# A change to a kernel

A Trainium2 kernel in Tile. Each change is traced through the code before it is run; then its result is given, and at the end why.

## The inputs

From the reference program:

~~~python
D_MODEL = 1024
BATCH = 1
SEQ = 512
DEPTH = 2
HEAD_DIM = 64
SB_HEADS = 8
SB_WIDTH = SB_HEADS * HEAD_DIM
NSA_HEADS = 8
NSA_KV_HEADS = 2
NSA_GROUP = NSA_HEADS // NSA_KV_HEADS
NSA_WIDTH = NSA_HEADS * HEAD_DIM
NSA_KV_WIDTH = NSA_KV_HEADS * HEAD_DIM
NSA_BRANCHES = 3
CMP_LEN = 32
CMP_STRIDE = 16
CMP_HIDDEN = 256
SEL_BLOCK = 64
SEL_TOP_N = 8
WINDOW = 512
Q_BLOCK = 128
ROPE_THETA = 10000.0
NORM_EPS = 1e-6
FORCED_BONUS = 1e4
NEG_INF = -1e30
IN_SPLITS = (SB_WIDTH, SB_WIDTH, SB_WIDTH, SB_WIDTH,
             NSA_WIDTH,
             NSA_KV_WIDTH, NSA_KV_WIDTH,
             NSA_KV_WIDTH, NSA_KV_WIDTH,
             NSA_KV_WIDTH, NSA_KV_WIDTH,
             NSA_BRANCHES * NSA_HEADS,
             NSA_WIDTH,
             D_MODEL, D_MODEL)
N_IN = 4 * SB_WIDTH + NSA_WIDTH + 6 * NSA_KV_WIDTH + NSA_BRANCHES * NSA_HEADS + NSA_WIDTH + 2 * D_MODEL
kernel_name = 'hybrid_stickbreak_nsa_block'
_drawn_inputs = setup_inputs
def setup_inputs(seed: int = 0) -> dict:
    key = jax.random.key(seed)
    ks = jax.random.split(key, 14)
    f32 = jnp.float32
    x = jax.random.normal(ks[0], (BATCH, SEQ, D_MODEL), f32)
    offsets = jax.random.randint(ks[1], (BATCH, 1), 0, SEQ, dtype=jnp.int32)
    positions = (jnp.arange(SEQ, dtype=jnp.int32)[None, :] + offsets).astype(jnp.int32)
    norm_g = 1.0 + 0.02 * jax.random.normal(ks[2], (DEPTH, D_MODEL), f32)
    w_in = jax.random.normal(ks[3], (DEPTH, D_MODEL, N_IN), f32) * D_MODEL ** -0.5
    q_norm_g = 1.0 + 0.02 * jax.random.normal(ks[4], (DEPTH, HEAD_DIM), f32)
    k_norm_g = 1.0 + 0.02 * jax.random.normal(ks[5], (DEPTH, NSA_BRANCHES, HEAD_DIM), f32)
    cmp_pe = 0.1 * jax.random.normal(ks[6], (DEPTH, 2, CMP_LEN, HEAD_DIM), f32)
    cmp_w1 = jax.random.normal(ks[7], (DEPTH, 2, CMP_LEN * HEAD_DIM, CMP_HIDDEN), f32) * (CMP_LEN * HEAD_DIM) ** -0.5
    cmp_b1 = 0.01 * jax.random.normal(ks[8], (DEPTH, 2, CMP_HIDDEN), f32)
    cmp_w2 = jax.random.normal(ks[9], (DEPTH, 2, CMP_HIDDEN, HEAD_DIM), f32) * CMP_HIDDEN ** -0.5
    w_up_a = jax.random.normal(ks[10], (DEPTH, SB_WIDTH, D_MODEL), f32) * SB_WIDTH ** -0.5
    w_up_b = jax.random.normal(ks[11], (DEPTH, NSA_WIDTH, D_MODEL), f32) * NSA_WIDTH ** -0.5
    w_out = jax.random.normal(ks[12], (DEPTH, D_MODEL, D_MODEL), f32) * D_MODEL ** -0.5
    return {'x': x, 'positions': positions, 'norm_g': norm_g, 'w_in': w_in,
            'q_norm_g': q_norm_g, 'k_norm_g': k_norm_g, 'cmp_pe': cmp_pe,
            'cmp_w1': cmp_w1, 'cmp_b1': cmp_b1, 'cmp_w2': cmp_w2,
            'w_up_a': w_up_a, 'w_up_b': w_up_b, 'w_out': w_out}
def setup_inputs(seed=0):
    import zlib
    import numpy as np
    out = dict(_drawn_inputs(seed))
    spreads = {}
    factors = {'norm_g': 5.504, 'q_norm_g': 8.0, 'k_norm_g': 8.0, 'cmp_pe': 4.383, 'cmp_b1': 8.0}
    for name, (base, spread) in spreads.items():
        noise = np.random.default_rng([zlib.crc32(name.encode()), seed]).standard_normal(out[name].shape)
        drawn = base * np.exp(spread * noise) if base else spread * noise
        out[name] = __import__('jax').numpy.asarray(drawn.astype(out[name].dtype))
    for name, factor in factors.items():
        out[name] = (out[name] * factor).astype(out[name].dtype)
    return out
~~~

## The kernel

This version passes the check below. Parts that the changes do not touch are left out, as marked.

~~~python
import heapq
import math
from collections import deque
from contextlib import ExitStack
import numpy as np
import concourse.bass as bass
import concourse.tile as tile
from concourse import mybir
from concourse._compat import with_exitstack
from concourse.masks import make_identity
F32 = mybir.dt.float32
F32R = mybir.dt.float32r
BF16 = mybir.dt.bfloat16
I32 = mybir.dt.int32
AF = mybir.ActivationFunctionType
ALU = mybir.AluOpType
AX = mybir.AxisListType
PSUM = bass.MemoryType.PSUM
P = 128
S = 512
D = 1024
KD = D // P
NT = S // P
DEPTH = 2
NIN = 5912
HD = 64
C_SQ, C_SK, C_SV, C_SZ, C_NQ = 0, 512, 1024, 1536, 2048
C_KC, C_VC, C_KS, C_VS, C_KW, C_VW = 2560, 2688, 2816, 2944, 3072, 3200
C_NG, C_NZ, C_GA, C_GB = 3328, 3352, 3864, 4888
NCMP = 31
EPS = 1e-6
NEG = -1e30
VN = 280
PRIO = 300
N_WARM = (3, 2, 2, 1)
LAT = {'norm': 5.0, 'mlp_t': 11.5, 'mlp_w2': 4.2, 'mlp_k': 16.0, 'sb0': 3.8, 'sb': 5.7, 'ang': 1.5, 'sin': 0.5}
PRIO_SB = 600
PRIO_EV = 900
X_GAP = (3.5, 3.4)
Y_GAP = 1.5
F_GAP = ((0.0, 1.5), (5.0, 7.0))
Y_LAT = (9.8, 9.2, 10.2)
UNITS = ((0, 1), (2,), (3,))
N_GATE = 13
# ... lines 45 to 64 left out
):
    nc = tc.nc
    V, A, T, G = nc.vector, nc.scalar, nc.tensor, nc.gpsimd
    ctx.enter_context(tc.manual_schedule(engines={mybir.EngineType.PE}))
    cp = ctx.enter_context(tc.tile_pool(name="cp", bufs=1))
    hp = ctx.enter_context(tc.tile_pool(name="hp", bufs=KD))
    wraw = ctx.enter_context(tc.tile_pool(name="wraw", bufs=4))
    wsp = ctx.enter_context(tc.tile_pool(name="wsp", bufs=3))
    zp = ctx.enter_context(tc.tile_pool(name="zp", bufs=1))
    gp = ctx.enter_context(tc.tile_pool(name="gp", bufs=1))
    wk = ctx.enter_context(tc.tile_pool(name="wk", bufs=6))
    ps = ctx.enter_context(tc.tile_pool(name="ps", bufs=1, space=PSUM))
    dram = ctx.enter_context(tc.tile_pool(name="dr", bufs=1, space=bass.MemoryType.DRAM))
    def bank(tag, bufs):
        return ps.tile([P, 512], F32, tag=tag, name=tag, bufs=bufs)
    def acc_bank():
        return bank("acc", 2)
    def s_bank():
        return bank("S", 4)
    def o_bank():
        return bank("o", 1)
    def t_bank():
        return bank("tp", 1)
    gin = cp.tile([16, P], F32, name="gin")
    nc.scalar.dma_start(gin, norm_g.rearrange("l (k p) -> (l k) p", p=P))
    cst = cp.tile([P, 34], F32, name="cst")
    nc.scalar.dma_start(cst, consts_in)
    mpos_i = cp.tile([HD, 32], I32, name="mpos_i")
# ... lines 93 to 96 left out
    identf = cp.tile([P, P], F32, name="identf")
    make_identity(nc, identf)
    onesf = cp.tile([P, P], F32, name="onesf")
    V.memset(onesf, 1.0)
    eps_t = cp.tile([P, 1], F32, name="eps_t")
    V.memset(eps_t, EPS)
    lneps = cp.tile([P, 1], F32, name="lneps")
    V.memset(lneps, math.log(EPS))
    halfpi = cp.tile([P, 1], F32, name="halfpi")
    V.memset(halfpi, math.pi / 2)
    xs = [dram.tile([KD, P, S], F32, name=f"xs{l}") for l in range(depth)]
    r_bc = cp.tile([P, S], F32, name="r_bc")
    r_col = cp.tile([P, NT], F32, name="r_col")
    cols = cp.tile([P, 32], F32, name="cols")
    with tc.high_priority(offset=3000):
        pt = t_bank()
        T.transpose(pt[:, 0:16], gin, identf[0:16, 0:16])
        tc.keep_in_program_order(V.tensor_copy(cols[:, 0:16], pt[:, 0:16]))
    class H:
        pass
    def order(ins, before):
        tc.add_manual_dep(ins.ins, before.ins.name,
                          mybir.DependencyInfo(mybir.DependencyClass.NoSync, mybir.DependencyReason.DATA),
                          reason="table order")
    def load_table(name, after=()):
        ld = tc.keep_in_program_order(A.preload_act_table_set(name))
        for i in after:
            order(ld, i)
        return ld
    def load_exp_ln(after=()):
        return load_table("natural_log_exp_and_others", after)
    lns, exps, sigs = deque(maxlen=10), deque(maxlen=10), deque(maxlen=2)
    def act_ln(dst, src, **kw):
        lns.append(act_exp(dst, src, AF.Ln, **kw))
    def sigmoid_exp_ln(dst, src):
        A.activation(dst, src, AF.Abs)
        A.activation(dst, dst, AF.Exp, scale=-1.0)
        act_ln(dst, dst, bias=1.0)
        V.scalar_tensor_tensor(dst, src, 0.0, dst, op0=ALU.min, op1=ALU.subtract)
        A.activation(dst, dst, AF.Exp)
    def copy_pool(dst, src):
        return G.tensor_scalar(dst, src, 1.0, 0.0, op0=ALU.mult, op1=ALU.add)
    blk = cp.tile([P, P], F32, name="blk")
    V.memset(blk, 0.0)
    for g in range(2):
        V.memset(blk[g * HD:(g + 1) * HD, g * HD:(g + 1) * HD], 1.0 / HD)
    nones = cp.tile([P, P], F32R, name="nones")
    V.tensor_scalar(nones, onesf, -1.0, None, op0=ALU.mult)
    scr = wk.tile([P, P], F32, tag="wk", name="scr")
    G.affine_select(scr, onesf, pattern=[[-1, P]], compare_op=ALU.is_ge, fill=0.0, base=0, channel_multiplier=1)
    ntri = cp.tile([P, P], F32R, name="ntri")
    V.tensor_scalar(ntri, scr, -1.0, None, op0=ALU.mult)
    mk_sb = cp.tile([P, P], F32, name="mk_sb")
    V.memset(mk_sb, -NEG)
    G.affine_select(mk_sb, mk_sb, pattern=[[1, P]], compare_op=ALU.is_gt, fill=NEG, base=0, channel_multiplier=-1)
    mk_n = cp.tile([P, P], F32, name="mk_n")
    V.memset(mk_n, 0.0)
    G.affine_select(mk_n, mk_n, pattern=[[-1, P]], compare_op=ALU.is_ge, fill=NEG, base=0, channel_multiplier=1)
    mk_c = cp.tile([P, NT, 32], F32, name="mk_c")
# ... lines 156 to 160 left out
    valid = cp.tile([P, NT], F32, name="valid")
# ... lines 162 to 167 left out
    MAGIC = 12582912.0
    def reduce_angle(ang, kt):
        V.tensor_scalar(kt, ang, 1.0 / (2 * math.pi), MAGIC, op0=ALU.mult, op1=ALU.add)
        V.tensor_scalar(kt, kt, MAGIC, None, op0=ALU.subtract)
        for c in (C1, C2, C3):
            V.scalar_tensor_tensor(ang, kt, -c, ang, op0=ALU.mult, op1=ALU.add)
        V.tensor_scalar(ang, ang, -3.1415925, 3.1415925, op0=ALU.max, op1=ALU.min)
    cos_t = cp.tile([P, S], F32, name="cos_t")
    sin_t = cp.tile([P, S], F32, name="sin_t")
    cos_m = cp.tile([HD, 32], F32, name="cos_m")
    sin_m = cp.tile([HD, 32], F32, name="sin_m")
    pe_t = cp.tile([P, DEPTH, 2, 32], F32, name="pe_t")
    vcz = cp.tile([P, 2, P], F32, name="vcz")
    V.memset(vcz, 0.0)
    load_exp_ln()
    sin_tab = H()
    sin_tab.load, sin_tab.n = None, 0
    def act_exp(dst, src, func, **kw):
        ins = A.activation(dst, src, func, **kw)
        if sin_tab.n > 0:
            sin_tab.n -= 1
            order(ins, sin_tab.load)
        return ins
    def angles_load():
        pos_i = wk.tile([P, S], I32, tag="wk", name="pos_i")
        nc.sync.dma_start(pos_i, positions[0:1, :].to_broadcast([P, S]))
        pc.later(LAT["ang"], lambda: angles_reduce(pos_i))
    def angles_reduce(pos_i):
        first = V.tensor_copy(sin_t, pos_i)
        V.tensor_scalar(sin_t, sin_t, cst[:, 0:1], None, op0=ALU.mult)
        reduce_angle(sin_t, cos_t)
        order(V.tensor_copy(sin_m, mpos_i), first)
        mp1 = cp.tile([HD, 1], F32, name="mp1")
        V.tensor_reduce(mp1, sin_m, axis=AX.X, op=ALU.add)
        V.tensor_scalar(mp1, mp1, 1.0 / 32, None, op0=ALU.mult)
        V.tensor_scalar(sin_m, cst[:HD, 2:34], mp1, None, op0=ALU.mult)
        reduce_angle(sin_m, cos_m)
        pc.later(LAT["sin"], angles_sin)
    def angles_sin():
        A.activation(cos_t, sin_t, AF.Abs)
        A.activation(cos_m, sin_m, AF.Abs)
        sins = [A.activation(cos_t, cos_t, AF.Sin, bias=halfpi, scale=-1.0),
                A.activation(sin_t, sin_t, AF.Sin, scale=cst[:, 1:2]),
                A.activation(cos_m, cos_m, AF.Sin, bias=halfpi[:HD], scale=-1.0),
                A.activation(sin_m, sin_m, AF.Sin)]
        for i in sins:
            for j in lns:
                order(i, j)
        sin_tab.load, sin_tab.n = load_exp_ln(sins), 8
    def finish_r(hs):
        pr = t_bank()
        T.matmul(pr, onesf, hs.ssq, start=True, stop=True)
        y0 = wk.tile([P, S], F32, tag="wk", name="ry0")
        yy = wk.tile([P, S], F32, tag="wk", name="ryy")
        A.activation(y0, pr, AF.Ln, bias=eps_t, scale=1.0 / D)
        A.activation(y0, y0, AF.Exp, scale=-0.5)
        A.activation(yy, y0, AF.Square)
        vv = wk.tile([P, S], F32, tag="wk", name="rvv")
# ... lines 226 to 230 left out
    def eps_over_r2(hs):
        A.activation(hs.er, r_bc, AF.Ln)
        A.activation(hs.er, hs.er, AF.Exp, scale=-2.0, bias=lneps)
    def finish_r_col():
        pt = t_bank()
        for i in range(NT):
            T.transpose(pt[:, i * 2:i * 2 + 1], r_bc[0:1, i * P:(i + 1) * P], identf[0:1, 0:1])
        V.tensor_copy(r_col, pt[:, 0:2 * NT].rearrange("p (i t) -> p i t", t=2)[:, :, 0])
    def split_x(hs, l, k, xk):
        hh = hp.tile([P, S], F32R, tag="hh", name="hh")
        hl = hp.tile([P, S], F32R, tag="hl", name="hl")
        gc = cols[:, l * KD + k:l * KD + k + 1]
        A.activation(hh, xk, AF.Copy, scale=gc)
        V.scalar_tensor_tensor(hl, xk, gc, hh.bitcast(F32), op0=ALU.mult, op1=ALU.subtract)
        hs.hh.append(hh)
        hs.hl.append(hl)
    def x_block(hs, l, k, xk):
        G.dma_start(xs[l][k], xk)
        sq = wk.tile([P, S], F32, tag="wk", name="xsq")
        if k == 0:
            A.activation(hs.ssq, xk, AF.Square)
        else:
            A.activation(sq, xk, AF.Square)
            V.tensor_add(hs.ssq, hs.ssq, sq)
        split_x(hs, l, k, xk)
    def new_h(ssq=None):
        hs = H()
        hs.hh, hs.hl, hs.ssq = [], [], ssq
        return hs
    class Pacer:
        def __init__(self):
            self.now = 0.0
            self.seq = 0
            self.due = []
            self.fill = deque()
        def tick(self, us):
            self.now += us
        def later(self, us, fn):
            self.seq += 1
            heapq.heappush(self.due, (self.now + us, self.seq, fn))
        def run_due(self, force=False):
            while self.due and (force or self.due[0][0] <= self.now):
                heapq.heappop(self.due)[2]()
                force = False
        def step(self):
            self.run_due()
            if self.fill:
                if next(self.fill[0], "end") == "end":
                    self.fill.popleft()
                return True
            if self.due:
                self.run_due(force=True)
                return True
            return False
        def pump(self, us):
            end = self.now + us
            while self.now < end and self.fill:
                self.step()
        def until(self, cond):
            while not cond():
                assert self.step()
        def drain(self):
            while self.step():
                pass
    pc = Pacer()
    def mm(out, lhsT, rhs, start, stop, us, **kw):
        T.matmul(out, lhsT, rhs, start=start, stop=stop, **kw)
        pc.tick(us)
    def tr(out, in_, ident):
        T.transpose(out, in_, ident)
        pc.tick(0.11)
    W = H()
    W.plan, W.raw, W.split, W.i, W.ahead, W.first = [], {}, {}, 0, 3, 3
    W.hold = W.last = None
    def w_load(i):
        key = W.plan[i]
        kind, l = key[0], key[1]
        raw = wraw.tile([P, 1120], F32, tag="raw", name="raw")
# ... lines 309 to 329 left out
        elif kind == "up":
            ms = slice(key[2] * P, (key[2] + 1) * P)
            rv = raw[:, :1024].rearrange("p (k c) -> p k c", k=KD)
            nc.sync.dma_start(rv[:, 0:4], w_up_a[l].rearrange("(r p) c -> p r c", p=P)[:, :, ms])
            for g in range(2):
                nc.sync.dma_start(rv[g * HD:(g + 1) * HD, 4:8],
                                  w_up_b[l, g * 256:(g + 1) * 256].rearrange("(r p) c -> p r c", p=HD)[:, :, ms])
        else:
            rv = raw[:, :1024].rearrange("p (k c) -> p k c", k=KD)
            nc.sync.dma_start(rv, w_out[l].rearrange("(k p) c -> p k c", p=P)[:, :, key[2] * P:(key[2] + 1) * P])
        W.raw[i] = rv
    eng = H()
    eng.copy = A.copy
    def w_split(i):
# ... lines 344 to 348 left out
        hi = wsp.tile([P, 1120], F32R, tag="hi", name="whi")[:, :n].rearrange("p (k c) -> p k c", k=rv.shape[1])
        lo = wsp.tile([P, 1120], F32R, tag="lo", name="wlo")[:, :n].rearrange("p (k c) -> p k c", k=rv.shape[1])
        with tc.high_priority(offset=3000 if i < W.first else PRIO):
            for ins in (eng.copy(hi, rv), V.tensor_sub(lo, rv, hi.bitcast(F32))):
                if i < W.first:
                    tc.keep_in_program_order(ins)
            if W.hold is not None:
                order(ins, W.hold)
                W.hold = None
        W.split[i] = (hi, lo)
    def w_ahead(i):
        for j in range(i, min(i + 4, len(W.plan))):
            if j not in W.raw:
                w_load(j)
        for j in range(i, min(i + W.ahead, len(W.plan))):
            if j not in W.split:
                w_split(j)
    def w_get(*key):
        i = W.i
        assert W.plan[i] == key, (W.plan[i], key)
        W.i += 1
        w_ahead(i)
        return W.split[i]
    def gemm_k(po, wh, wl, ah, al):
        n = len(ah)
        for k in range(n):
            mm(po, wh[:, k], ah[k], k == 0, False, 0.216)
            mm(po, wl[:, k], ah[k], False, False, 0.216)
            mm(po, wh[:, k], al[k], False, k == n - 1, 0.216)
    def gemm(po, wh, wl, ah, al):
        n = len(ah)
        for k in range(n):
            mm(po, wh[:, k], ah[k], k == 0, False, 0.216)
            yield
            mm(po, wh[:, k], al[k], False, False, 0.216)
            yield
        for k in range(n):
            mm(po, wl[:, k], ah[k], False, k == n - 1, 0.216)
            yield
    def proj(l, kind, c):
        wh, wl = w_get(kind, l, c)
        po = acc_bank()
        yield from gemm(po, wh, wl, hs.hh, hs.hl)
        return po
    def proj_tok(l, pieces, evac, bank_of=lambda i: acc_bank()):
        n = sum(m for _, m in pieces)
        h0 = w_get("tok", l, pieces, 0)
        h1 = w_get("tok", l, pieces, 1)
        for i in range(NT):
            po = bank_of(i)
            sl = slice(i * P, (i + 1) * P)
            for k in range(KD):
                wh, wl = (h0, h1)[k // 4]
                hh, hl = hs.hh[k][:, sl], hs.hl[k][:, sl]
                mm(po[:, :n], hh, wh[:, k % 4], k == 0, False, 0.113)
                mm(po[:, :n], hh, wl[:, k % 4], False, False, 0.113)
                mm(po[:, :n], hl, wh[:, k % 4], False, k == KD - 1, 0.113)
                yield
            evac(i, po)
    def wkt(name):
        return wk.tile([P, S], F32, tag="wk", name=name)
    def norm_rope(po, gcol, done):
        xq = wkt("xq")
        sq = wkt("sq")
        with tc.high_priority(offset=PRIO_EV):
            A.activation(sq, po, AF.Square)
            A.activation(xq, po, AF.Copy)
        def rest():
            pm = t_bank()
            mm(pm, blk, sq, True, True, 0.86)
            y0 = wkt("y0")
            vv = sq
            with tc.high_priority(offset=PRIO):
                V.tensor_add(vv, pm, hs.er)
                act_ln(y0, vv)
            yy = wkt("yy")
            A.activation(y0, y0, AF.Exp, scale=-0.5)
            A.activation(yy, y0, AF.Square)
            V.tensor_mul(yy, vv, yy)
            V.scalar_tensor_tensor(yy, yy, -3.0, y0, op0=ALU.add, op1=ALU.mult)
            V.scalar_tensor_tensor(xq, xq, gcol, yy, op0=ALU.mult, op1=ALU.mult)
            rot = vv
            for g in range(2):
                for h in range(2):
                    a, b = g * HD + h * 32, g * HD + (1 - h) * 32
                    nc.sync.dma_start(rot[a:a + 32], xq[b:b + 32])
            qc = yy
            G.tensor_mul(qc, xq, cos_t)
            V.tensor_mul(rot, rot, sin_t)
            V.tensor_add(rot, qc, rot)
            done(rot)
        pc.later(LAT["norm"], rest)
    def stack_q(X, q):
        for g in range(2):
            a, b = slice(g * HD, (g + 1) * HD), slice((1 - g) * HD, (2 - g) * HD)
            A.activation(X[a, g], q[a], AF.Copy)
            V.tensor_sub(X[b, g], q[a], X[a, g].bitcast(F32))
    VS_P = [((C_SV + c * 256, 256),) for c in range(2)]
    VN_P = ((C_VS, 128), (C_VW, 152))
    def sb_plan(l, j):
        return [("col", l, C_SQ + j * P), ("col", l, C_SK + j * P)]
    def tok_plan(l, p):
        return [("tok", l, p, 0), ("tok", l, p, 1)]
    X_FILL = [('q', 0), ('sq', 1), ('sk', 1), ('sq', 2), ('sk', 2), ('cmp', 0), ('vs', 1), ('mlp', 0), ('sq', 3), ('mlp', 1),
              ('sk', 3), ('k', 0), ('mlp', 2), ('k', 1), ('mlp', 3), ('vn', 0), ('q', 1), ('q', 2), ('q', 3)]
    Y_FILL = [("z", 0), ("g", 0), ("g", 1), ("g", 2), ("g", 3), ("z", 1), ("g", 4), ("g", 5), ("z", 2),
              ("g", 6), ("g", 7), ("z", 3)] + [("g", a) for a in range(8, N_GATE)]
    G_TAGS = [("gv", 4), ("sph0", 2), ("spl0", 2), ("e", 2), ("w", 2), ("sK2", 2), ("gx", 2)]
    def gate_col(a):
        return (C_GA, C_GB)[a % 2] + a // 2 * P
    def g_tile(tag, dt=F32, n=S):
        return gp.tile([P, n], dt, tag=tag, name=tag, bufs=dict(G_TAGS)[tag])
# ... lines 461 to 484 left out
    x_sb = [zp.tile([P, D], F32, tag=f"y{i}", name=f"x_sb{i}") for i in range(NT)]
    W.raw[0] = wraw.tile([P, 1120], F32, tag="raw", name="raw")[:, :1024].rearrange("p (k c) -> p k c", k=KD)
    w0 = w_in[0].rearrange("(k p) c -> p k c", p=P)[:, :, C_SQ:C_SQ + P]
    for hf in range(2):
# ... lines 489 to 492 left out
    W.split[0] = tuple(wsp.tile([P, 1120], F32R, tag=t, name=f"w{t}")[:, :1024].rearrange("p (k c) -> p k c", k=KD)
# ... lines 494 to 496 left out
    ssc = cp.tile([P, 4, 2 * NT], F32, name="ssc")
    keep = tc.keep_in_program_order
    def first_split(hf):
        ks = slice(4 * hf, 4 * hf + 4)
        with tc.high_priority(offset=3000):
            keep(copy_pool(W.split[0][0][:, ks], W.raw[0][:, ks]))
            keep(V.tensor_sub(W.split[0][1][:, ks], W.raw[0][:, ks], W.split[0][0][:, ks].bitcast(F32)))
    def first_sq(i, hf):
        xv = x_sb[i][:, hf * S:(hf + 1) * S]
        with tc.high_priority(offset=3000):
            keep(A.activation(g_tile("gx"), xv, AF.Square, accum_out=ssc[:, 0, 2 * i + hf:2 * i + hf + 1]))
    def first_tr(hf, pos):
        for i in range(NT):
            if hf == 0:
                for _ in range(N_WARM[i]):
                    T.matmul(warm[:, :P], onesf, onesf, start=True, stop=True)
            for n, po in enumerate(pos):
                k = 4 * hf + n
                tr(po[:, i * P:(i + 1) * P], x_sb[i][:, k * P:(k + 1) * P], identf)
        return pos
    first_xk = {}
    def first_x(k, po):
        hh = hp.tile([P, S], F32R, tag="hh", name="hh")
        hl = hp.tile([P, S], F32R, tag="hl", name="hl")
        gc = cols[:, k:k + 1]
        with tc.high_priority(offset=3000):
            keep(A.activation(hh, po, AF.Copy, scale=gc))
            keep(V.scalar_tensor_tensor(hl, po, gc, hh.bitcast(F32), op0=ALU.mult, op1=ALU.subtract))
        hs.hh.append(hh)
        hs.hl.append(hl)
    def first_copy(k, po):
        xk = g_tile(("e", "w", "sph0", "spl0")[k % 4])
        with tc.high_priority(offset=3000):
            keep(A.copy(xk, po))
        first_xk[k] = xk
    def first_r():
        q = ssc[:, 0].rearrange("p (i h) -> p i h", h=2)
        ms, y0, yy = ssc[:, 1, 0:NT], ssc[:, 2, 0:NT], ssc[:, 3, 0:NT]
# ... lines 535 to 537 left out
        A.activation(y0, y0, AF.Exp, scale=-0.5)
# ... lines 539 to 543 left out
        for i in range(NT):
            dg = wk.tile([P, P], F32, tag="wk", name="dg")
# ... lines 546 to 548 left out
    def first_r_bc(dgs):
        po = t_bank()
        for i in range(NT):
            mm(po[:, i * P:(i + 1) * P], onesf, dgs[i], True, True, 0.214)
        A.copy(r_bc, po)
        eps_over_r2(hs)
    def first_pe():
        smin = wk.tile([8, 2, HD], F32, tag="wk", name="smin")
        pein = wk.tile([P, 2, HD], F32, tag="wk", name="pein")
# ... lines 558 to 561 left out
        def first_pe_t():
            pt = t_bank()
            T.transpose(pt[:, 0:P], pein.rearrange("p a d -> p (a d)"), identf)
            T.transpose(pt[:, P:P + 8], smin.rearrange("p a d -> p (a d)"), identf[0:8, 0:8])
            V.tensor_copy(pe_t.rearrange("p l a c -> p (l a c)"), pt[:, 0:P])
            V.tensor_scalar(cols[:, 16:18], pt[:, P:P + 2], -1.0 / 16, None, op0=ALU.mult)
            V.tensor_scalar(cols[:, 18:24], pt[:, P + 2:P + 8], -0.5, None, op0=ALU.mult)
        pc.later(8.0, first_pe_t)
    for l in range(depth):
        yt = [zp.tile([P, 2, S], F32, tag="y0", name="y")] + [None] * 3
        hs.er = yt[0][:, 1]
        last = l == depth - 1
        with ExitStack() as lc:
            at = lc.enter_context(tc.tile_pool(name=f"at{l}", bufs=1, reuse_waits="tile"))
# ... lines 576 to 578 left out
            kN1 = [at.tile([P, NT, 2, P], F32R, name=f"kN1{g}") for g in range(2)]
            kN2 = at.tile([P, NT, 2, P], F32R, name="kN2")
            vN = at.tile([P, NT, VN], F32, name="vN")
            w2t = at.tile([P, 2, 2, HD], F32, name="w2t")
            gkc = at.tile([HD, HD], F32, name="gkc")
            kC = at.tile([P, 2, 2, 32], F32R, name="kC")
            f_t = [zp.tile([P, 8, P], F32, tag=f"y{2 + hf}", name=f"f_t{hf}") for hf in range(2)]
            f_v = [f.rearrange("p k (a g c) -> p k a g c", a=2, g=2) for f in f_t]
            def prep_vs(c):
                def evac_s(i, po):
                    with tc.high_priority(offset=PRIO_EV):
                        V.tensor_scalar(vS[i][:, c * 256:(c + 1) * 256], po[:, :256], r_col[:, i:i + 1], None,
                                        op0=ALU.mult)
                yield from proj_tok(l, VS_P[c], evac_s, lambda i: s_bank() if c == 0 and i < 2 else acc_bank())
                done.add(("vs", c))
            def prep_vn():
                def evac_n(i, po):
                    with tc.high_priority(offset=PRIO_EV):
                        A.activation(vN[:, i], po[:, :VN], AF.Copy, scale=r_col[:, i:i + 1])
                yield from proj_tok(l, VN_P, evac_n)
                vg = wk.tile([P, NT, VN - 256], F32, tag="wk", name="vg")
                V.tensor_copy(vg, vN[:, :, 256:])
                sigmoid_exp_ln(vN[:, :, 256:], vg)
                done.add("vn")
            def prep_cmp():
                for f in f_v:
                    V.memset(f[:, :, :, :, NCMP:], 0.0)
                for a, c in ((0, C_KC), (1, C_VC)):
# ... lines 607 to 610 left out
                    for g in range(2):
                        gs = slice(g * HD, (g + 1) * HD)
                        pe_v = pe_t[gs, l, a].rearrange("p (k t) -> p k t", t=2)
                        src = ct[gs].rearrange("p (c k t) -> p k t c", k=8, t=2)
                        def block(hf, a=a, g=g, src=src, pe_v=pe_v):
                            for t in range(2):
                                V.tensor_tensor(
                                    f_v[hf][t * HD:(t + 1) * HD, :, a, g, 0:NCMP],
                                    src[:, :, t, hf:hf + NCMP],
                                    pe_v[:, hf * 8:(hf + 1) * 8, t:t + 1].to_broadcast([HD, 8, NCMP]),
                                    op=ALU.add)
                        pc.later(F_GAP[0][g], lambda block=block: block(0))
                        pc.later(F_GAP[1][g], lambda block=block: block(1))
            def prep_k(b):
                po = yield from proj(l, "col", (C_KS, C_KW)[b])
                def fin(kk):
                    kv = kk.rearrange("p (i k) -> p i k", i=NT)
                    for g in range(2):
                        gs = slice(g * HD, (g + 1) * HD)
                        A.activation(kN1[g][gs, :, b], kv[gs], AF.Copy)
                        A.dma_start(kN1[g][(1 - g) * HD:(2 - g) * HD, :, b].bitcast(F32), kN1[g][gs, :, b].bitcast(F32))
                        V.tensor_sub(kN2[gs, :, b], kv[gs], kN1[g][gs, :, b].bitcast(F32))
                    done.add(("k", b))
                norm_rope(po, cols[:, 18 + 3 * l + 1 + b:18 + 3 * l + 2 + b], fin)
            mlp = H()
            def prep_mlp(q):
                wm = [w_get("w1", l, a, q) for a in range(2)]
                if q == 0:
                    mlp.u = at.tile([P, 256], F32, name="mlp_u")
                    b1t = wk.tile([P, 256], F32, tag="wk", name="b1t")
# ... lines 641 to 657 left out
            def mlp_act():
                with tc.high_priority(offset=PRIO_SB):
                    u1 = mlp.u
                    s1 = g_tile("e", n=256)
                    sigmoid_exp_ln(s1, u1)
                    V.tensor_mul(u1, u1, s1)
                    pc.later(LAT["mlp_t"], lambda: mlp_t(u1))
            def mlp_t(u1):
                with tc.high_priority(offset=PRIO_SB):
                    pt = t_bank()
                    for t in range(2):
                        tr(pt[:, t * P:(t + 1) * P], u1[:, t * P:(t + 1) * P], identf)
                    ht = g_tile("w", n=256).rearrange("p (t c) -> p t c", t=2)
                    V.tensor_copy(ht.rearrange("p t c -> p (t c)"), pt[:, :256])
                    hv2 = g_tile("w", n=256).rearrange("p (t a c) -> p t a c", t=2, a=2)
                    for t in range(2):
                        V.tensor_copy(hv2[:, t], ht[:, t:t + 1, HD:P].to_broadcast([P, 2, HD]))
                    pc.later(LAT["mlp_w2"], lambda: mlp_w2(ht, hv2))
            def mlp_w2(ht, hv2):
                with tc.high_priority(offset=PRIO_SB):
# ... lines 678 to 683 left out
                    kc_t = at.tile([HD, HD], F32, name="kc_t")
# ... lines 685 to 689 left out
                    ksq = at.tile([HD, HD], F32, name="ksq")
                    ksv = at.tile([HD, 4], F32, name="ksv")
# ... lines 692 to 700 left out
                    kr = at.tile([HD, 2, HD], F32, name="kr")
# ... lines 702 to 708 left out
                    pc.later(LAT["mlp_k"], lambda: mlp_k(kr))
            def mlp_k(kr):
                with tc.high_priority(offset=PRIO_SB):
                    pt = t_bank()
# ... lines 713 to 722 left out
            def sb_tiles(j):
                R = H()
                R.sX = px.tile([P, 2, S], F32R, tag="sX", name="sX", bufs=2)
                R.sK1 = px.tile([P, 2, S], F32R, tag="sK1", name="sK1", bufs=2)
                R.sK2 = g_tile("sK2", F32R)
                return R
            def sb_evac_q(R, po):
                q = wkt("q")
                with tc.high_priority(offset=PRIO_EV):
                    V.scalar_tensor_tensor(q, po, 0.125, r_bc, op0=ALU.mult, op1=ALU.mult)
                    stack_q(R.sX, q)
            def sb_evac_k(R, po):
                kk = wkt("kk")
                with tc.high_priority(offset=PRIO_EV):
                    first = V.tensor_mul(kk, po, r_bc)
                    for g in range(2):
                        gs = slice(g * HD, (g + 1) * HD)
                        A.activation(R.sK1[gs, g], kk[gs], AF.Copy)
                        A.dma_start(R.sK1[(1 - g) * HD:(2 - g) * HD, g].bitcast(F32), R.sK1[gs, g].bitcast(F32))
                        V.tensor_sub(R.sK2[gs], kk[gs], R.sK1[gs, g].bitcast(F32))
                return first
            def proj_sbq(j):
                sb_in[j] = sb_tiles(j)
                po = yield from proj(l, "col", C_SQ + j * P)
                sb_evac_q(sb_in[j], po)
            def proj_sbk(j):
                po = yield from proj(l, "col", C_SK + j * P)
                sb_evac_k(sb_in[j], po)
                pc.later(LAT["sb"], lambda: done.add(("sb", j)))
            def set_nX(j, q):
                nX = at.tile([P, 2, S], F32R, tag="nX", name="nX", bufs=2)
                stack_q(nX, q)
                n_in[j] = nX
            def proj_nq(j):
                po = yield from proj(l, "pair", C_NQ + j * HD)
                def fin(q):
                    if j < 2:
                        set_nX(j, q)
                    else:
                        n_q[j] = g_tile("gx")
                        V.tensor_copy(n_q[j], q)
                    done.add(("q", j))
                norm_rope(po, cols[:, 16 + l:17 + l], fin)
            def proj_z(j):
                zt = py.tile([P, 2, S], F32, tag="P", name="zt", bufs=5)
# ... lines 768 to 771 left out
                sg = py.tile([P, 2, S], F32, tag="P", name="sg", bufs=5)
# ... lines 773 to 787 left out
            def proj_g(a):
                po = yield from proj(l, "col", gate_col(a))
                g = g_tile(g_tags[a])
                with tc.high_priority(offset=PRIO_EV):
                    V.tensor_mul(g, po, r_bc)
                gates[a] = g
            def sb_qk(t):
                j, kb = t // NT, NT - 1 - t % NT
                R = sb_in[j]
# ... lines 797 to 815 left out
            def sb_split(t):
                j, kb = t // NT, NT - 1 - t % NT
                R = sb_in[j]
                n = S - kb * P
                with tc.high_priority(offset=PRIO_SB):
                    for h in range(2):
                        e = R.e[h]
                        sp = [g_tile(f"sp{t}0", F32R) if kb == 0 else px.tile([P, n], F32R, tag=f"sp{t}{kb}", name="sp", bufs=2)
# ... lines 824 to 829 left out
                        if kb == NT - 1:
                            R.sum[h] = px.tile([P, 2 * P], F32, tag="sum", name="sum", bufs=2)
# ... lines 832 to 836 left out
            def sb_cs(t):
                j, kb = t // NT, NT - 1 - t % NT
                R = sb_in[j]
# ... lines 840 to 855 left out
            def sb_sum(R, h, kb, n):
                h0, l0 = (u[:, P:] for u in R.sp[h, kb])
                s = R.sum[h][:, P * (kb - 1):] if kb == 2 else R.sum[h]
                with tc.high_priority(offset=PRIO_SB):
                    copy_pool(h0, s)
                    G.tensor_sub(l0, s, h0.bitcast(F32))
            def sb_pv(t):
                j, kb = t // NT, NT - 1 - t % NT
                R = sb_in[j]
# ... lines 865 to 871 left out
                if kb == 0:
                    if j:
                        yt[j] = zp.tile([P, 2, S], F32, tag=f"y{j}", name="y")
                    A.activation(yt[j][:, 0], R.o, AF.Copy)
            def cmp_qk(j):
# ... lines 877 to 884 left out
                sc = py.tile([P, NT, 2, 32], F32, tag="sc", name="sc", bufs=1)
                st = py.tile([P, 3, NT, 2], F32, tag="st", name="st", bufs=2)
# ... lines 887 to 899 left out
            def cmp_t(sc):
                pt = t_bank()
                scf = sc.rearrange("p i g c -> p (i g c)")
                for t in range(2):
                    tr(pt[:, t * P:(t + 1) * P], scf[:, t * P:(t + 1) * P], identf)
                pcT = py.tile([P, 2, P], F32, tag="pcT", name="pcT", bufs=1)
                A.activation(pcT.rearrange("p t q -> p (t q)"), pt[:, :256], AF.Copy)
                return pcT
            def cmp_pv(pcT):
                o = o_bank()
                for i in range(NT):
                    mm(o[:, i * P:(i + 1) * P], vcz[:, i % 2], pcT[:, i // 2], i == 0, False, 0.22,
                       skip_group_check=True)
                return o
            def nsa_blocks(un):
                return [(i, kb) for i in reversed(un) for kb in range(i + 1)]
            def nsa_qk(j, un):
# ... lines 917 to 924 left out
                pr = [py.tile([P, NT, 2, P], F32, tag="P", name="pr", bufs=5) for _ in range(2)]
                mx = py.tile([P, 2, 2, 2], F32, tag="mx", name="mx", bufs=3)
                dn = py.tile([P, 2, 2, 2], F32, tag="dn", name="dn", bufs=3)
                rc = py.tile([P, 2, 2, 2], F32, tag="rc", name="rc", bufs=3)
                sb = [[s_bank()[:, :(b - a) * 256] for _, a, b, _ in segs] for _ in range(2)]
                for n, (i, a, b, _) in enumerate(segs):
                    for g in range(2):
                        gs = slice(g * HD, (g + 1) * HD)
                        mm(sb[g][n], nX[gs, g, i * P:(i + 1) * P], kN2[gs, a:b].rearrange("p k t c -> p (k t c)"),
                           True, False, (b - a) * 256 * .00022)
                for n, (i, a, b, _) in enumerate(segs):
                    for g in range(2):
                        mm(sb[g][n], nX[:, g, i * P:(i + 1) * P], kN1[g][:, a:b].rearrange("p k t c -> p (k t c)"),
                           False, True, (b - a) * 256 * .00043)
                gate = vN[:, :, 264:280].rearrange("p i (t g r) -> p i t g r", t=2, g=2)
                for g in range(2):
                    for n, (i, a, b, _) in enumerate(segs):
                        if b == i + 1:
                            dg = sb[g][n][:, (b - a - 1) * 256:].rearrange("p (t c) -> p t c", t=2)
                            V.tensor_tensor(dg, dg, mk_n[:, None, :].to_broadcast([P, 2, P]), op=ALU.add)
                        V.tensor_reduce(mx[:, n, g], sb[g][n].rearrange("p (k t c) -> p t k c", t=2, c=P), axis=AX.XY,
                                        op=ALU.max, negate=True)
                    if one:
                        V.tensor_tensor(mx[:, 0, g], mx[:, 0, g], mx[:, 1, g], op=ALU.min)
                    for n, (i, a, b, o) in enumerate(segs):
                        sv = sb[g][n].rearrange("p (k t c) -> p t k c", t=2, c=P)
                        for t in range(2):
                            exps.append(A.activation(pr[g][:, o:o + b - a, t], sv[:, t], AF.Exp,
                                                     bias=mx[:, 0 if one else n, g, t:t + 1],
                                                     accum_out=dn[:, n, g, t:t + 1]))
                    if one:
                        V.tensor_add(dn[:, 0, g], dn[:, 0, g], dn[:, 1, g])
                    for n, (i, a, b, o) in enumerate(segs[:1] if one else segs):
                        V.reciprocal(rc[:, n, g], dn[:, n, g])
                        V.tensor_mul(rc[:, n, g], rc[:, n, g], gate[:, i, :, g, j])
                        e = at_slot if one else o + b - a
                        for t in range(2):
                            V.tensor_scalar(pr[g][:, o:e, t], pr[g][:, o:e, t], rc[:, n, g, t:t + 1], None, op0=ALU.mult)
                return pr
            def nsa_t(pr, un, gap):
                pTs = []
                for slot in range(len(nsa_blocks(un))):
                    pt = t_bank()
                    ptv = pt.rearrange("p (g t q) -> p g t q", g=2, t=2)
                    for g in range(2):
                        for t in range(2):
                            tr(ptv[:, g, t], pr[g][:, slot, t], identf)
                    pT = py.tile([P, 2, 2, P], F32, tag="pT", name="pT", bufs=NT)
                    with tc.high_priority(offset=PRIO_SB):
                        A.activation(pT.rearrange("p g t q -> p (g t q)"), pt, AF.Copy)
                    pTs.append(pT)
                    pc.pump(gap)
                return pTs
            def nsa_pv(o, pTs, un):
                for (i, kb), pT in zip(nsa_blocks(un), pTs):
                    qs = slice(i * P, (i + 1) * P)
                    for t in range(2):
                        for g in range(2):
                            mm(o[g * HD:(g + 1) * HD, qs], vN[:, kb, t * P + g * HD:t * P + (g + 1) * HD],
                               pT[:, g, t], False, kb == i and t == 1, 0.115, skip_group_check=True)
            def nsa_o(j, o):
                if ("z", j) in done:
                    V.scalar_tensor_tensor(yt[j][:, 1], o, 0.5, yt[j][:, 1], op0=ALU.mult, op1=ALU.mult)
                else:
                    A.activation(yt[j][:, 1], o, AF.Copy)
                done.add(("o", j))
            fills = {"sq": proj_sbq, "sk": proj_sbk, "vs": prep_vs, "cmp": lambda a: prep_cmp(), "k": prep_k,
                     "mlp": prep_mlp, "vn": lambda a: prep_vn(), "q": proj_nq, "g": proj_g, "z": proj_z}
            eng.copy = copy_pool
            with ExitStack() as lx:
                px = lx.enter_context(tc.tile_pool(name=f"px{l}", bufs=1, reuse_waits="tile"))
                vS = [g_tile("gv") for _ in range(NT)]
                R = sb_in[0] = sb_tiles(0)
                if l == 0:
# ... lines 999 to 1008 left out
                def first_mm(k, u, part=(0, 1)):
                    wh, wl = pq[u]
                    if 0 in part:
                        mm(po[u], wh[:, k], hs.hh[k], k == 0, False, 0.216)
                        mm(po[u], wl[:, k], hs.hh[k], False, False, 0.216)
                    if 1 in part:
                        mm(po[u], wh[:, k], hs.hl[k], False, k == KD - 1, 0.216)
                if l == 0:
                    def part(ks):
                        for k in ks:
                            first_mm(k, 0, (0,))
                            if k % 4:
                                first_mm(k - 1, 0, (1,))
                            if k % 4 == 3:
                                first_mm(k, 0, (1,))
# ... lines 1024 to 1068 left out
                def resume():
                    W.ahead = 3
                    w_ahead(W.i)
# ... lines 1072 to 1075 left out
                NS = 4 * NT
                for t in range(NS + 2):
# ... lines 1078 to 1080 left out
                    if t < NS:
                        j = t // NT
                        pc.until(lambda: ("sb", j) in done)
                        R = sb_in[j]
# ... lines 1085 to 1094 left out
            with ExitStack() as ly:
                py = ly.enter_context(tc.tile_pool(name=f"py{l}", bufs=1, reuse_waits="tile"))
                pc.fill.extend([fills[kind](a) for kind, a in Y_FILL])
                NU = len(UNITS)
# ... lines 1099 to 1130 left out
        with ExitStack() as lc:
            up = lc.enter_context(tc.tile_pool(name=f"up{l}", bufs=1, reuse_waits="tile"))
            yh, yl = [], []
            for b in range(2):
                for j in range(4):
                    th = up.tile([P, S], F32R, name=f"yh{b}{j}")
                    tl = up.tile([P, S], F32R, name=f"yl{b}{j}")
                    A.activation(th, yt[j][:, b], AF.Copy)
                    V.tensor_sub(tl, yt[j][:, b], th.bitcast(F32))
                    yh.append(th)
                    yl.append(tl)
            def run(g):
                try:
                    while True:
                        next(g)
                except StopIteration as e:
                    return e.value
            for a in range(N_GATE, 2 * KD):
                run(proj_g(a))
            sig_table = load_table("sigmoid_and_others", exps)
            mh, ml = [], []
            for m in range(KD):
                ga, gb = gates[2 * m], gates[2 * m + 1]
                for g in (ga, gb):
                    sigs.append(A.activation(g, g, AF.Sigmoid))
                    order(sigs[-1], sig_table)
                hi, lo = w_get("up", l, m)
                for b, g in enumerate((ga, gb)):
                    po = s_bank()
                    bs = slice(b * 4, b * 4 + 4)
                    gemm_k(po, hi[:, bs], lo[:, bs], yh[bs], yl[bs])
                    V.tensor_mul(g, g, po)
                V.tensor_add(ga, ga, gb)
                if m < 4:
                    t2 = zp.tile([P, 2, S], F32R, tag=f"y{m}", name="m")
                    th, tl = t2[:, 0], t2[:, 1]
                else:
                    th = up.tile([P, S], F32R, name=f"mh{m}")
                    tl = up.tile([P, S], F32R, name=f"ml{m}")
                A.activation(th, ga, AF.Copy)
                V.tensor_sub(tl, ga, th.bitcast(F32))
                mh.append(th)
                ml.append(tl)
            if not last:
                hs2 = new_h(g_tile("gx"))
            for n in range(KD):
                hi, lo = w_get("out", l, n)
                po = acc_bank()
                xo = g_tile("gv")
                nc.sync.dma_start(xo, xs[l][n])
                gemm_k(po, hi, lo, mh, ml)
                xk = g_tile("e")
                with tc.high_priority(offset=PRIO_SB):
                    V.tensor_add(xk, po, xo)
                if not last:
                    x_block(hs2, l + 1, n, xk)
                else:
                    def store(n=n, xk=xk):
                        pt = s_bank()
                        for i in range(NT):
                            tr(pt[:, i * P:(i + 1) * P], xk[:, i * P:(i + 1) * P], identf)
                        xo2 = g_tile("w").rearrange("p (i c) -> p i c", i=NT)
                        A.activation(xo2.rearrange("p i c -> p (i c)"), pt, AF.Copy)
                        nc.sync.dma_start(out[0].rearrange("(i p) c -> p i c", p=P)[:, :, n * P:(n + 1) * P], xo2)
                    pc.later(2.0, store)
                    pc.run_due()
            while pc.due:
                pc.run_due(force=True)
            if not last:
                load_exp_ln(sigs)
                hs = hs2
_INS = ['x', 'positions', 'norm_g', 'w_in', 'q_norm_g', 'k_norm_g', 'cmp_pe', 'cmp_w1', 'cmp_b1', 'cmp_w2',
        'w_up_a', 'w_up_b', 'w_out']
_OUTS = [((1, S, D), 'float32')]
def shape_constants():
    inv = (10000.0 ** (-np.arange(32) / 32.0)).astype(np.float32)
    c = np.zeros((P, 34), np.float32)
    c[:, 0] = inv[np.arange(P) % 32]
    c[:, 1] = np.where(np.arange(P) % HD < 32, -1.0, 1.0)
    c[:, 2:] = inv
    return c
def kernel(**inputs):
    import concourse.bacc as _bacc
    from concourse.bass_utils import run_bass_kernel_spmd as _run
    nc = _bacc.Bacc("TRN2", target_bir_lowering=False, num_devices=1)
    arrays, args = {}, []
    given = [(n, np.ascontiguousarray(inputs[n])) for n in _INS] + [("consts", shape_constants())]
    for name, a in given:
        arrays[f"in_{name}_dram"] = a
        args.append(nc.dram_tensor(f"in_{name}_dram", a.shape, mybir.dt.from_np(a.dtype), kind="ExternalInput").ap())
    for i, (shape, dtype) in enumerate(_OUTS):
        dt = mybir.dt.from_np(np.dtype(dtype))
        args.append(nc.dram_tensor(f"out_{i}_dram", shape, dt, kind="ExternalOutput").ap())
# ... lines 1224 to 1228 left out
~~~

## The check

Each version is built for the chip and then run in the instruction-level simulator with its race detector on. The run must end, and the outputs must be finite and agree with the reference within bounds. A version can fail by a data race, a semaphore race, a deadlock, NaN or inf, wrong values, a read of memory that it has not written, or a refusal by the build. The simulator fills memory that was never written with NaN and refuses most reads of bytes that still belong to an earlier tile. Tile gives a tile its slot at its first write; tiles of one tag take their slots in the order in which the code first writes them, while other ready work may be reordered; a deadlock over slots is found when the kernel is built.

## Change 1, to the kernel above

~~~diff
--- before.py
+++ after.py
@@ -33,7 +33,7 @@
 VN = 280
 PRIO = 300
 N_WARM = (3, 2, 2, 1)
-LAT = {'norm': 5.0, 'mlp_t': 11.5, 'mlp_w2': 4.2, 'mlp_k': 16.0, 'sb0': 3.8, 'sb': 5.7, 'ang': 1.5, 'sin': 0.5}
+LAT = {'norm': 6.5, 'mlp_t': 11.5, 'mlp_w2': 4.2, 'mlp_k': 16.0, 'sb0': 3.8, 'sb': 5.7, 'ang': 1.5, 'sin': 0.5}
 PRIO_SB = 600
 PRIO_EV = 900
 X_GAP = (3.5, 3.4)
@@ -136,10 +136,10 @@
         A.activation(dst, dst, AF.Exp)
     def copy_pool(dst, src):
         return G.tensor_scalar(dst, src, 1.0, 0.0, op0=ALU.mult, op1=ALU.add)
-    blk = cp.tile([P, P], F32, name="blk")
-    V.memset(blk, 0.0)
+    blk = cp.tile([P, P], F32R, name="blk")
+    V.memset(blk.bitcast(F32), 0.0)
     for g in range(2):
-        V.memset(blk[g * HD:(g + 1) * HD, g * HD:(g + 1) * HD], 1.0 / HD)
+        V.memset(blk[g * HD:(g + 1) * HD, g * HD:(g + 1) * HD].bitcast(F32), 1.0 / HD)
     nones = cp.tile([P, P], F32R, name="nones")
     V.tensor_scalar(nones, onesf, -1.0, None, op0=ALU.mult)
     scr = wk.tile([P, P], F32, tag="wk", name="scr")
@@ -413,10 +413,15 @@
         with tc.high_priority(offset=PRIO_EV):
             A.activation(sq, po, AF.Square)
             A.activation(xq, po, AF.Copy)
+        y0 = wkt("y0")
+        sh, sl = y0.bitcast(F32R), sq.bitcast(F32R)
+        with tc.high_priority(offset=PRIO):
+            A.activation(sh, sq, AF.Copy)
+            V.tensor_sub(sl, sq, sh.bitcast(F32))
         def rest():
             pm = t_bank()
-            mm(pm, blk, sq, True, True, 0.86)
-            y0 = wkt("y0")
+            mm(pm, blk, sh, True, False, 0.23)
+            mm(pm, blk, sl, False, True, 0.23)
             vv = sq
             with tc.high_priority(offset=PRIO):
                 V.tensor_add(vv, pm, hs.er)
~~~

### Trace

1. The hunks in order.
   - `LAT['norm']` goes from 5.0 to 6.5. This is the virtual PE time between `norm_rope` and its `rest`.
   - `blk`, [128,128] in pool `cp`, becomes F32R. Its three memsets write through `.bitcast(F32)`.
   - `norm_rope`: `y0` (pool `wk`, tag `wk`, bufs=6, [128,512] F32) is now created and written before `rest`. It holds `sh`, the rounded `sq`. `sl` overwrites `sq` in place.
   - In `rest`, one F32 matmul into the `tp` bank becomes two F32R matmuls with flags (True, False) and (False, True). The tick falls from 0.86 to 0.46.

2. The LAT line on its own. `pc.later` pushes `now + us`, and `run_due` calls `rest` when `due[0][0] <= now`. Only `mm`, `tr` and `tick` move `now`. Consumers wait on `done.add(("q", j))` and `("k", b)` inside `fin`, so a later `rest` cannot be read too early. What the delay changes is how much is held open in the meantime. Step 7 takes that up.

3. `blk`. The zero memset covers all 128×128. Then two 64×64 blocks at partitions 0 and 64 get 1/64. Both values are powers of two or zero, so a reduced mantissa keeps them exact. Does a bitcast view count as the write of the tile? `A.dma_start(R.sK1[...].bitcast(F32), ...)` writes an F32R tile through the same kind of view, and the matmuls then read it. The writer of every byte of `blk` is therefore known. The only printed reader is `norm_rope`. Whether a left-out line of `mlp_w2` reads `blk` is not shown. The tile size is unchanged.

4. Values of `sh` and `sl`. `A.activation(sq, po, AF.Square)` writes `sq`. `A.activation(sh, sq, AF.Copy)` writes `y0` through an F32R view and rounds. `V.tensor_sub(sl, sq, sh.bitcast(F32))` reads `sq` and writes the same bytes at the same index.
   - Can the in-place write clobber an unread element? The Trainium skill's VectorE page warns of partial overlap in 2-port mode for single-source operations. This is a two-tensor operation with exact overlap, and `tensor_tensor` has no 2-port mode. Each element is read before its own result is written.
   - Both inputs start at partition 0, so the different-quadrant hang condition does not arise.
   - high + low recovers the square to well beyond one rounding. The sum of `blk*sh` and `blk*sl` is the mean square per head.

5. PSUM. `pm = t_bank()` is 128×512 fp32, exactly one 2 KiB bank. The first matmul has start=True over all 128 partitions and 512 columns, and the second has start=False over the same region. PE issues both with nothing between them, because `rest` emits them in a row. The Trainium skill's PSUM page says a matmul without `first_mm` adds where the bit is set, and the first matmul set every bit. The group is sound.

6. Reuse after the matmuls. `vv = sq`, and `V.tensor_add(vv, pm, hs.er)` overwrites `sl` after the second matmul has produced `pm`. `act_ln(y0, vv)` overwrites `sh` after `vv`, hence after both matmuls. Later `rot = vv` and `qc = yy` are as before. No reader expects the old `sq`, so the arithmetic holds.

7. Slots of tag `wk`. `wk` has six slots. Live set per outstanding `norm_rope`:
   - Before: `xq`, `sq` between call and `rest`, which is 2. `rest` adds `y0` and `yy`, making 4.
   - After: `xq`, `sq`, `y0` are all written at the call, which is 3. `rest` adds `yy`, making 4.
   
   Two calls open when the first `rest` runs:
   - Before: 2 + 2 + `y0` + `yy` = 6, which fits exactly.
   - After: 3 + 3 = 6, and `yy` is a seventh.
   
   Could one of the six be released before `yy` is written? `yy` is first written by `A.activation(yy, y0, AF.Square)`. For the first call, `y0` is read by that instruction and by the later `scalar_tensor_tensor`. `vv` is read by `V.tensor_mul(yy, vv, yy)`. `xq` is read by `V.scalar_tensor_tensor(xq, xq, gcol, yy, ...)`. All come at or after `yy`. For the second call, `xq`, `sq` and `y0` are read by its own `rest`, whose `yy` comes later in tag order and whose matmuls come later in the manual PE order. None can be released. Reordering other ready work does not free a slot. If two calls overlap so, it is a cycle.

8. Do two calls overlap? Adjacent norm users in `X_FILL` are checked.
   - `('q',0)` is followed by `('sq',1)`, whose `q` tile is transient: written, then read by `stack_q`. That is 3 + 1, and no PE work is needed to free it.
   - `('k',0)` and `('k',1)` have `('mlp',2)` between them. `('k',1)` and `('q',1)` have `('mlp',3)` and `('vn',0)` between them, and vn alone ticks 4·8·3·0.113 = 10.8.
   - `('q',1)`, `('q',2)`, `('q',3)` are back to back.

9. Timing of the q run. `proj` drives `gemm` with 8 k: 16 matmuls in the first loop and 8 in the second, 24 × 0.216 = 5.184.
   - q1 calls `norm_rope` at T. The old due time T+5.0 is below T+5.184. After the 24th matmul of q2 the generator yields, and the next `step` calls `run_due` before resuming it. So q1's `rest` ran before q2's `norm_rope`.
   - New due time T+6.5. On the step after q2's 24th matmul, `now` is T+5.184, nothing is due, and q2 opens with `xq`, `sq`, `y0`: six slots held. q3 then advances, and at T+6.5 q1's `rest` asks for `yy`.
   - q2→q3 repeats the pattern, and layer 1 repeats both.

10. What could break the overlap? Stick-breaking matmuls issued between pumps also tick, and 1.316 µs of them inside the 5.184 span would make the `rest` run first. The body of the t loop that places the pumps (1078–1094), `sb_qk`, `sb_cs`, `sb_pv` and `fill_plan` are partly left out, so the exact interleaving is not shown. `X_GAP` is about 3.5, so a pump may end inside a q projection, and the amount then ticked depends on block width n: 128 to 512. A q run served by `pc.until` or `drain` has no such ticks. Four adjacent pairs over two layers must all escape.

11. Remaining places. `smin` and `pein` are opened in `first_pe` for 8.0 µs. With q0's three and `yy` that is 6, which fits. The `tp` bank still has one buffer, taken and read within `rest`. The F32R matmul operands come from an F32R-output activation and subtraction.

12. Weighing. Numerics, PSUM flags and in-place writes close. The slot count does not. With `y0` moved before the delay and the delay longer than one 5.184 projection, consecutive q projections hold all six `wk` slots while `yy` needs a seventh. The left-out SB ticks could separate the pairs, so this is likely rather than certain. The forecast is a slot deadlock found when the kernel is built.

Verdict before the run: it deadlocks (chance of passing: 36 in 100).

### Result

The version deadlocked.

~~~text
DeadlockException: Deadlock detected!
Tile yy_2185 (needed by I-2187, InstActivation from kernel.py::431) is waiting for a slot of tag 'wk' of pool 'wk' (bufs=6); all of that tag's slots are held by sq_2099, sq_2164, xq_2098, xq_2163, y0_2102, y0_2167.
Tile whi_2449 (needed by I-2451, InstTensorScalarPtr from kernel.py::138) is waiting for a slot of tag 'hi' of pool 'wsp' (bufs=3); all of that tag's slots are held by whi_2108, whi_2172, whi_2397.
Tile raw_2706 (needed by I-2707, InstDMACopy from kernel.py::317) is waiting for a slot of tag 'raw' (without tag= or offset=, a tile's tag is its name) of pool 'wraw' (bufs=4); all of that tag's slots are held by raw_2395, raw_2447, raw_2540, raw_2592.
If the tiles on a line above must be live at the same time, raise bufs= for their tag or give some of them another tag.
  line 1229, in kernel: with tile.TileContext(nc) as tc:
~~~

## Trying a fix

Steps 7 and 9 found it: in the message, `xq_2098`, `sq_2099`, `y0_2102` and `xq_2163`, `sq_2164`, `y0_2167` hold all six `wk` slots that `yy_2185` needs. The `LAT` line set it off; `'norm'` must stay below 5.184, and 5.0 spares `wk` a seventh slot.

~~~diff
--- before.py
+++ after.py
@@ -34,5 +34,5 @@
 PRIO = 300
 N_WARM = (3, 2, 2, 1)
-LAT = {'norm': 6.5, 'mlp_t': 11.5, 'mlp_w2': 4.2, 'mlp_k': 16.0, 'sb0': 3.8, 'sb': 5.7, 'ang': 1.5, 'sin': 0.5}
+LAT = {'norm': 5.0, 'mlp_t': 11.5, 'mlp_w2': 4.2, 'mlp_k': 16.0, 'sb0': 3.8, 'sb': 5.7, 'ang': 1.5, 'sin': 0.5}
 PRIO_SB = 600
 PRIO_EV = 900
~~~

At 5.0, `run_due` emits the first `rest` before the next q projection reaches `norm_rope`, so `yy` precedes the second call's tiles in tag order and four slots suffice for it. The early split and both F32R matmuls stay. Pool sizes do not change. The risks left are the tick of 0.46 instead of 0.86, which shifts later work slightly, and left-out users of `wk` while `y0` is held early. Both look small. Chance of passing: 87 in 100.

The patched version was refused by the build.

~~~text
DOES NOT COMPILE: [INTERNAL_ERROR] [NCC_INLA001] Unhandled exception with message: === BIR verification failed ===
Reason: Instruction output is consumed by FP32r matmult I-728 but is not rounded to FP32r
Instruction: I-731
Opcode: Activation
Instruction Source: (Activation: I-731)Source Kernel "kernel:"File "kernel.py",line 186
Output index: 0
Argument AP:
Access Pattern: [[512,128],[1,512]]
Offset: 0
Memory Location: {y0_649}@SB<0,166752>(128x2048)#Internal DebugInfo: <y0_649||[128, 512]>
[cut]
~~~

### A second try, on top of the first

The run shows the slot fault gone; a second one that it hid now shows. The message is cut at the end. Its I-731 is the Activation of line 186, `act_exp`, writing `y0_649`, which FP32r matmult I-728 consumes. `sh` is only an F32R view of `y0`, and `act_ln(y0, vv)` later writes that tile as F32. The verifier faults that output though the matmul comes first, so it judges the tile by its writers. The line `sh, sl = y0.bitcast(F32R), sq.bitcast(F32R)` set it off. `sq`, written by Square as F32, has the same slip; whether `blk`, filled by F32 memsets, has it too is not shown. Here the compute instructions that write the tile of `sh` or of `sl` must all round. `sh` and `sl` get their own; `sq` becomes transient, and `y0` and `vv` open in `rest`.

~~~diff
--- before.py
+++ after.py
@@ -138,7 +138,9 @@
         return G.tensor_scalar(dst, src, 1.0, 0.0, op0=ALU.mult, op1=ALU.add)
     blk = cp.tile([P, P], F32R, name="blk")
-    V.memset(blk.bitcast(F32), 0.0)
+    blk_f = wk.tile([P, P], F32, tag="wk", name="blk_f")
+    V.memset(blk_f, 0.0)
     for g in range(2):
-        V.memset(blk[g * HD:(g + 1) * HD, g * HD:(g + 1) * HD].bitcast(F32), 1.0 / HD)
+        V.memset(blk_f[g * HD:(g + 1) * HD, g * HD:(g + 1) * HD], 1.0 / HD)
+    V.tensor_scalar(blk, blk_f, 1.0, None, op0=ALU.mult)
     nones = cp.tile([P, P], F32R, name="nones")
     V.tensor_scalar(nones, onesf, -1.0, None, op0=ALU.mult)
@@ -414,6 +416,6 @@
             A.activation(sq, po, AF.Square)
             A.activation(xq, po, AF.Copy)
-        y0 = wkt("y0")
-        sh, sl = y0.bitcast(F32R), sq.bitcast(F32R)
+        sh = wk.tile([P, S], F32R, tag="wk", name="sh")
+        sl = wk.tile([P, S], F32R, tag="wk", name="sl")
         with tc.high_priority(offset=PRIO):
             A.activation(sh, sq, AF.Copy)
@@ -423,5 +425,6 @@
             mm(pm, blk, sh, True, False, 0.23)
             mm(pm, blk, sl, False, True, 0.23)
-            vv = sq
+            y0 = wkt("y0")
+            vv = wkt("vv")
             with tc.high_priority(offset=PRIO):
                 V.tensor_add(vv, pm, hs.er)
~~~

Every matmul operand of `norm_rope` now has only rounding writers, the way `nones` and `hh`/`hl` are made. Slots: the call peaks at `xq`, `sq`, `sh`, `sl`, falls to three, and after the matmuls `xq`, `vv`, `y0`, `yy` make four, so the tag of six should hold. `blk_f` is freed during setup, and pool sizes stay. Risks are a left-out F32 use of `blk` and left-out `wk` tiles held across a call. Chance of passing: 82 in 100.

The patched version passed the check.

The run confirms that slots and rounding both pass. The patched version was not run on a chip. The patch cures both faults for the check, keeping the early split and F32R matmuls; it gives up the delay of 6.5 and adds tiles. No run tested the `blk_f` hunk alone. Try 1's "must stay below 5.184" does not hold for the layout before the change, and it holds only for a pair of projections with no other ticks between them: with only `xq` and `sq` opened at the call and `y0` inside `rest`, as before the change, two open calls need 2 + 2 + 2 = 6 slots, which fits. The `blk` part guessed at the verifier.

## Why change 1 failed

A tile waits until a slot of its tag is free, and Tile gives the slots in the order in which the code first writes the tiles. This rule comes from the check's text and the first message. Before the change two things protected these lines: the delay of 5.0 lay under the 5.184 of one projection, and `y0` was opened only in `rest`.

The second rule comes from the build's message: an Activation whose output an FP32r matmult consumes must round it to FP32r; the kernel that passes also moves already rounded bytes into `kN1` by DMA. The one named there writes the whole `y0` tile as F32 after the matmul, so a view that rounds first did not satisfy the verifier. Before the change `norm_rope` had a plain F32 matmul, and the rule did not bear on it.

On a chip. The build stops while the instructions are being ordered, so no program exists and nothing reaches a chip.

The trace in hindsight. The forecast of a deadlock was right. Steps 7 and 9 decided it and hold. Step 10 left open whether ticks from left-out code separate the pairs; the first result shows that at least one pair overlaps.

The trace missed the refusal that the deadlock hid. Step 11 looked at the activation and subtraction that write `sh` and `sl`, but not at the F32 writers of the same tiles, of which step 6 names `act_ln(y0, vv)`. For `blk`, step 3 leaned on a DMA through a bitcast view, which does not show that an F32 memset is accepted; no run names `blk`.

The passing run bears out the high and low split of step 4 and the PSUM flags of step 5 within the check's bounds. The in-place subtraction of step 4 stays unsettled, since the patched version writes `sl` to its own tile. Whether it still needs 5.0 was not run either.

To carry over. When a change writes a pooled tile before a delayed callback instead of inside it, or lengthens that delay, count the tag's slots with as many calls open as the delay allows, plus the next tile that the callback must write before any can be freed. When a matmul operand becomes F32R, look at each writer of its tile, later reuse included, and where an activation or a tensor operation such as `tensor_sub` among them does not round, make it round or give the operand an F32R tile of its own.
